# A change to a kernel

A Trainium2 kernel in Tile. Each change is traced through the code before it is run; then its result is given, and at the end why.

## The inputs

From the reference program:

~~~python
D_MODEL = 1024
BATCH = 1
SEQ = 512
DEPTH = 1
CHUNK = 64
Q_BLOCK = 128
SB_WIDTH = D_MODEL // 2
SB_HEAD_DIM = 64
SB_HEADS = SB_WIDTH // SB_HEAD_DIM
ML_WIDTH = D_MODEL - SB_WIDTH
ML_HEADS = 4
ML_HEAD_DIM = ML_WIDTH // ML_HEADS
MIX_WIDTH = SB_WIDTH + ML_WIDTH
CONV_WIDTH = 4
IN_SIZES = (SB_WIDTH, SB_WIDTH, SB_WIDTH, 2 * ML_WIDTH, ML_WIDTH, ML_WIDTH, ML_HEADS, ML_HEADS)
IN_WIDTH = 3 * SB_WIDTH + 4 * ML_WIDTH + 2 * ML_HEADS
PEER_HEADS = 8
PEER_NKEYS = 128
PEER_EXPERTS = PEER_NKEYS * PEER_NKEYS
PEER_TOPK = 16
PEER_QDIM = 256
PEER_HALF = PEER_QDIM // 2
PEER_TOKEN_BLOCK = 128
N_MOD = 6
EPS = 1e-6
DEPTH_2 = 2
N_META = 16
EPS_2 = 1e-5
N_A_LAYERS = DEPTH_2 // 2
N_B_LAYERS = DEPTH_2 - N_A_LAYERS
DIFF_HEAD_DIM = 64
DIFF_HEADS = D_MODEL // (2 * DIFF_HEAD_DIM)
DIFF_V_DIM = 2 * DIFF_HEAD_DIM
ROPE_THETA = 500000.0
ROT_DIM = DIFF_HEAD_DIM // 4
MLA_HEADS = D_MODEL // 64
MLA_NOPE = 64
MLA_ROPE = 32
MLA_V = 64
Q_LORA = 3 * D_MODEL // 8
CONV_W = 3
def setup_inputs(seed=0):
    out = dict(first_inputs(seed))
    for name, value in second_inputs(seed + 1).items():
        if name != "x":
            out[name + "_2"] = value
    return out
def setup_inputs(seed=0):
    import zlib
    import numpy as np
    out = dict(_drawn_inputs(seed))
    spreads = {}
    factors = {'g_norm1': 3.521,
     'b_igate': 64.0,
     'g_q_sb': 5.896,
     'g_k_sb': 5.667,
     'g_out_sb': 3.327,
     'g_out_ml': 4.29,
     'a_lambda_q1_2': 8.0,
     'a_sub_norm_2': 3.963,
     'kv_norm_2': 8.0,
     'kv_a_norm_2': 8.0,
     'b_attn_norm_2': 8.0,
     'b_q_a_norm_2': 8.0,
     'ffn_norm_2': 3.373,
     'ffn_conv_b_2': 8.0,
     'final_norm_2': 8.071}
    for name, (base, spread) in spreads.items():
        noise = np.random.default_rng([zlib.crc32(name.encode()), seed]).standard_normal(out[name].shape)
        drawn = base * np.exp(spread * noise) if base else spread * noise
        out[name] = __import__('jax').numpy.asarray(drawn.astype(out[name].dtype))
    for name, factor in factors.items():
        out[name] = (out[name] * factor).astype(out[name].dtype)
    return out
~~~

## The kernel

This version passes the check below. Parts that the changes do not touch are left out, as marked.

~~~python
import math
from contextlib import ExitStack, contextmanager
import numpy as np
import concourse.bass as bass
import concourse.tile as tile
from concourse import mybir
from concourse._compat import with_exitstack
F32 = mybir.dt.float32
BF = mybir.dt.bfloat16
FR = mybir.dt.float32r
I32 = mybir.dt.int32
U32 = mybir.dt.uint32
# ... lines 13 to 16 left out
P = 128
# ... lines 18 to 26 left out
PE_H, PE_K, PE_N = 8, 16, 128
NSEL = PE_H * PE_K
# ... lines 29 to 46 left out
NCAND = sum(n for _, n in PAIRS)
# ... lines 48 to 56 left out
class Stream:
# ... lines 58 to 61 left out
    def ahead(self, i):
        def fetch(last):
            while self.fetched < min(last + 1, len(self.items)):
# ... lines 65 to 67 left out
        def cut(last):
            while self.made < min(last + 1, len(self.items)):
# ... lines 70 to 109 left out
    def name(self, s):
        self.uid += 1
        return f"{s}_{self.uid}"
# ... lines 113 to 187 left out
class Block2:
# ... lines 189 to 256 left out
    def psum(self, **tags):
        with self.c.tc.tile_pool(reuse_waits="tile", name=self.c.name("ps2"), bufs=1, space=PSUM) as pool:
# ... lines 259 to 261 left out
        return self.ps.tile([P, 2, 512], F32, tag="big", bufs=self.tags["big"], name=self.c.name("big"))
    def bank(self, tag="bank"):
        return self.ps.tile([P, 512], F32, tag=tag, bufs=self.tags[tag], name=self.c.name(tag))
    def flush(self):
        while self.posts:
# ... lines 267 to 333 left out
        ps = {}
# ... lines 335 to 383 left out
        tiles = [self.bank() for _ in range(NB + 1)]
# ... lines 385 to 413 left out
        ps = self.bank("f")
# ... lines 415 to 469 left out
    def probs(self, pool, parts, b, scale, lam):
# ... lines 471 to 475 left out
        s = self.sm.tile([P, 2, 2], F32, tag="sum", bufs=4, name=c.name("sum"))
        ps = [pool.tile([P, L], F32, tag="prob", bufs=5, name=c.name("prob")) for _ in maps]
# ... lines 478 to 512 left out
    def pv(self, at, atm, vt, vm, c0, w, o):
# ... lines 514 to 520 left out
        tiles = [self.bank(tag) for _ in range(nm)]
# ... lines 522 to 555 left out
        made, at, late = {}, {}, iter(())
# ... lines 557 to 582 left out
                at[h] = (pool.tile([P, NB, S], F32, tag="at", name=self.c.name("at")),
                         pool.tile([META, S], F32, tag="atm", name=self.c.name("atm")))
# ... lines 585 to 598 left out
    def diff(self, entry, xh, xl, start, started):
        c, nc, t, tc = self.c, self.c.nc, self.c.t, self.c.tc
        with ExitStack() as ctx:
# ... lines 602 to 655 left out
            def finish(h, at, atm):
                ps = self.bank("o")
                self.pv(at, atm, vt, vm, h * P, P, ps)
# ... lines 659 to 742 left out
    def mla(self, entry, xh, xl, yh, yl, drop):
        c, nc, t, tc = self.c, self.c.nc, self.c.t, self.c.tc
        with ExitStack() as ctx:
# ... lines 746 to 791 left out
                return (wk.tile([P, 3, L], F32, tag="at", name=c.name("lraw")),
                        wk.tile([P, L], F32, tag="lacc", name=c.name("lacc")))
# ... lines 794 to 854 left out
            def finish(h, at, atm):
# ... lines 856 to 859 left out
                self.pv(at, atm, vt, vm, h * 64, 64, ps[r0:r0 + 64])
# ... lines 861 to 899 left out
    def final(self, out):
        c, nc = self.c, self.c.nc
        with c.tc.tile_pool(reuse_waits="tile", name="fin", bufs=4) as pool:
# ... lines 903 to 928 left out
def block2(c, out, before, dbg=None):
# ... lines 930 to 960 left out
class Block1:
    def __init__(self, c, ctx):
# ... lines 963 to 965 left out
        self.dram = ctx.enter_context(tc.tile_pool(reuse_waits="tile", name="dram", bufs=1, space=bass.MemoryType.DRAM))
# ... lines 967 to 969 left out
    def psum(self, **tags):
        with self.c.tc.tile_pool(reuse_waits="tile", name=self.c.name("ps1"), bufs=1, space=PSUM) as pool:
# ... lines 972 to 975 left out
        return self.ps.tile(shape, F32, tag=tag, bufs=self.tags[tag], name=self.c.name(tag))
    def modulation(self, tiles, slots, ahead=2):
# ... lines 978 to 1001 left out
        nc.tensor.matmul(ps, lhsT=c.ones, rhs=sq, start=k == 0, stop=k == KD - 1)
# ... lines 1003 to 1022 left out
    def start(self, wk, hh, hl, q, k, vs, gq, stack):
# ... lines 1024 to 1062 left out
        self.crow = self.dram.tile([1, D], F32, name="crow")
# ... lines 1064 to 1110 left out
        tiles = [self.bank() for _ in range(NB)]
# ... lines 1112 to 1363 left out
    def mlstm(self, m2, wk, big, hh, hl, vm, ym, qk, og, rows, identb, closing):
# ... lines 1365 to 1456 left out
        def add():
            while adds:
# ... lines 1459 to 1484 left out
            def slot(i):
                return wk.tile([P, 1280], F32, tag=("su", "sp")[i % 2], name=c.name("wada"))
            mods = self.modulation(list(range(24, 32)), slot)
            tiles = [self.bank() for _ in range(NB)]
            for k0 in range(0, KD, 2):
                wh, wl = w.take(("v", k0))
                for kk in range(k0, k0 + 2):
                    s0 = slice((kk - k0) * 512, (kk - k0 + 1) * 512)
                    for b in range(NB):
                        sl = slice(b * P, (b + 1) * P)
                        c.mm3(tiles[b], hh[:, kk, sl], hl[:, kk, sl], wh[:, s0], wl[:, s0], kk == 0, kk == KD - 1)
                    if kk < 2:
                        for _ in range(3 - 2 * kk):
                            next(closing, None)
                        next(row, None)
                    next(mods)
                if k0 == 4:
                    biases()
            next(mods)
            mh = big.tile([P, KD, S], FR, tag="hh", name="mh")
            ml = big.tile([P, KD, S], FR, tag="hl", name="ml")
            for i in range(4):
                c.split(mh[:, i], ml[:, i], ym[:, i])
                nc.scalar.copy(vm[:, i], tiles[i])
        with self.psum(z=1, bank=5):
            x, em = weights(0)
            z = qk_scores(0)
            fill(1)
            late = iter(())
            def weigh():
                pw = wk.tile([P, 1280], F32, tag="sp", name=c.name("mp"))
                nc.vector.tensor_tensor(out=pw, in0=z[:, :1280], in1=x, op=ALU.mult)
                return pw
            pw = weigh()
            for h in range(ML_H):
                add()
                e0, p0 = em, pw
                if h + 1 < ML_H:
                    x, em = weights(h + 1)
                    z = qk_scores(h + 1)
                if h < 1:
                    fill(1)
                if h < ML_H - 1:
                    next(late, None)
                den, num = self.bank(), self.bank()
                for dst in (den, num):
                    for s in range(NB):
                        lhs = c.ones if dst is den else vm[:, s, h * P:(h + 1) * P]
                        mm(dst[:, s * P:], lhsT=lhs, rhs=p0[:, off[s]:off[s] + wid[s]], start=s == 0, stop=s == NB - 1)
                if h + 1 < ML_H:
                    pw = weigh()
                    last, late = late, head(h, num, den, e0)
                else:
                    next(late)
                    last, late = late, head(h, num, den, e0)
                next(late)
                fill(1)
                next(last, None)
            add()
            fill(1)
            next(late)
            mods = self.modulation(list(range(32, 40)), slot)
            fill(8)
            next(late)
            add()
        with self.psum(bank=7, norm=1):
            pn = self.bank("norm")
            for m in range(KD):
                if m % 2 == 0:
                    hi, lo = w.take(("b", m // 2))
                last = project("b", 4, m, hi, lo)
                next(mods)
                if m:
                    self.square(pn, m - 1)
                last()
            next(mods)
            self.wq = {i: w.take(("q", i)) for i in range(2)}
            self.square(pn, KD - 1)
            self.rstd = c.rstd(self.sm, pn, [P, S], D, EPS1, "prstd", self.st, bufs=2)
    def peer(self):
# ... lines 1565 to 1570 stand in the diff
        TD = ND * P
        with ExitStack() as ctx:
            big = ctx.enter_context(tc.tile_pool(reuse_waits="tile", name="pe", bufs=1))
            up = ctx.enter_context(tc.tile_pool(reuse_waits="tile", name="up", bufs=2))
            gep = [ctx.enter_context(tc.tile_pool(reuse_waits="tile", name="ge", bufs=STAGES[0]))]
            pu = ctx.enter_context(tc.tile_pool(reuse_waits="tile", name="pu", bufs=2, space=PSUM))
            hh = big.tile([P, KD, S], FR, name="phh")
            hl = big.tile([P, KD, S], FR, name="phl")
            tok = big.tile([P, D], F32, name="tok")
            gate = big.tile([P, NB, NSEL], F32, name="gate")
# ... lines 1581 to 1587 stand in the diff
            def fetch_u(last):
                for u in range(ahead_u["fetch"], min(last + 1, P)):
                    pool = spare(u)
                    uraw[u] = c.fetch(t["ut"][u], D, pool, 2 if pool is up else 3)
                    ahead_u["fetch"] = u + 1
            def cut_u(last):
                for u in range(ahead_u["cut"], min(last + 1, P)):
                    ucut[u] = c.cut(uraw.pop(u), D, spare(u), ahead_u["by"], u == 0)
                    ahead_u["cut"] = u + 1
            def u_chunks(u):
                hi, lo = ucut.pop(u)
                ps = pu.tile([P, 512], F32, tag="u", name=c.name("u"))
                for k in range(KD):
                    c.mm3(ps[:, :TD], hi[:, k * P:(k + 1) * P], lo[:, k * P:(k + 1) * P],
                          hh[:, k, P:], hl[:, k, P:], k == 0, k == KD - 1)
                    if k % 2 == 1 and k < KD - 1:
# ... lines 1604 to 1615 stand in the diff
                    else:
                        fetch_u(min(u + 4, LATE + 1))
                        cut_u(min(u + 3, LATE - (u < LATE - 1)))
                    for x in u_chunks(u):
                        if late is not None:
                            late()
                        late = x
                        yield
                late()
                yield
            fill = Filler(ahead())
            with tc.manual_schedule():
                fetch_u(1)
                cut_u(0)
                self.route(hh, hl, tok, gate, ef, fill)
                nc.vector.tensor_copy(idx, ef[:, 0])
                gep.append(ctx.enter_context(tc.tile_pool(reuse_waits="tile", name="ge2", bufs=STAGES[1] - STAGES[0])))
                ahead_u["by"] = nc.vector
                scratch = self.gates(gate, ef, fill)
                fill.drain()
            gep.append(ctx.enter_context(tc.tile_pool(reuse_waits="tile", name="ge3", bufs=AHEAD - STAGES[1])))
            lp = ctx.enter_context(tc.tile_pool(reuse_waits="tile", name="pl", bufs=2))
            yg = right.enter_context(tc.tile_pool(reuse_waits="tile", name="yg", bufs=1, side="right")).tile([P, D], F32, name="yg")
            gpx = ctx.enter_context(ExitStack())
            gp = gpx.enter_context(tc.tile_pool(reuse_waits="tile", name="gath", bufs=GB))
            ctx.enter_context(self.psum(y=ND))
            yd = [self.bank("y", 2) for _ in range(ND)]
            act = lp.tile([P, NSEL], F32, tag="act", bufs=1, name="act")
            nc.vector.memset(yg, 0.0)
            IC = 4
            vraw, vcut, gts, act_in = {}, {}, {}, {}
            gath, dots = {}, []
            def load_g(n):
                if n * IC >= P:
                    return
                gt = gts[n] = lp.tile([P, TD // 32, IC, 32], F32, tag="gt", name=c.name("gt"))
                nc.sync.dma_start(gt.rearrange("p g i x -> p g (i x)"),
                                  scratch[:, :, n * IC * 32:(n + 1) * IC * 32].rearrange("g j x -> j g x"))
# ... lines 1654 to 1663 stand in the diff
                                        in0=ge.pop(i).rearrange("p (g x) -> p g x", x=32),
                                        in1=gts[i // IC][:, :, i % IC, :], op=ALU.mult)
                vcut[i] = c.cut(vraw.pop(i), D)
                c.split(ph, pl, pv)
                act_in[i] = ph, pl
            def gather(k):
                if k < NSEL:
                    g = gath[k] = gp.tile([P, 2 * D], F32, tag="g", name=c.name("g"))
                    nc.gpsimd.indirect_dma_start(out=g, out_offset=None, in_=t["uv"],
                                                 in_offset=bass.IndirectOffsetOnAxis(ap=idx[:, k:k + 1], axis=0))
            def dot(k):
                j = lp.tile([P, D], BF, tag="junk", bufs=1, name=c.name("junk"))
                nc.vector.scalar_tensor_tensor(out=j, in0=gath[k][:, :D], scalar=1.0, in1=tok, op0=ALU.mult,
                                               op1=ALU.mult, accum_out=act[:, k:k + 1])
                dots.append(k)
            def axpy():
                for k in dots:
                    cf = lp.tile([P, 1], F32, tag="cf", name=c.name("cf"))
                    nc.scalar.activation(cf, act[:, k:k + 1], AF.Gelu)
                    nc.vector.tensor_tensor(out=cf, in0=cf, in1=gate[:, 0, k:k + 1], op=ALU.mult)
                    nc.vector.scalar_tensor_tensor(out=yg, in0=gath.pop(k)[:, D:], scalar=cf, in1=yg,
                                                   op0=ALU.mult, op1=ALU.add)
                    gather(k + GB)
                dots.clear()
            def u_tile(u):
                for late in u_chunks(u):
                    pass
                return late
            def gate2():
                cs = gp.tile([P, 2 * D], F32, tag="g", name=c.name("cs"))[:, :D]
                nc.sync.dma_start(cs, self.crow.to_broadcast([P, D]))
                raw = {}
                def load(j):
                    if j < 48:
                        raw[j] = gp.tile([P, 2, D], F32, tag="g", name=c.name("wada"))
                        nc.sync.dma_start(raw[j], t["w_ada"][j:j + 2].rearrange("m p x -> p m x"))
                load(40)
                load(42)
                for j in range(40, 48, 2):
                    yield
                    for e in range(2):
                        x = lp.tile([P, D], BF, tag="junk", bufs=1, name=c.name("junk"))
                        nc.vector.scalar_tensor_tensor(out=x, in0=raw[j][:, e], scalar=1.0, in1=cs, op0=ALU.mult,
                                                       op1=ALU.mult, accum_out=self.mod[:, j + e:j + e + 1])
                        yield
                    load(j + 4)
                nc.vector.tensor_tensor(out=self.mod[:, 40:48], in0=self.mod[:, 40:48], in1=c.col("b_ada", 40, 8),
# ... lines 1711 to 1745 stand in the diff
                    for b in range(ND):
                        sl = slice(b * P, (b + 1) * P)
                        for n in range(2):
                            c.mm3(yd[b][:, n], ph[:, sl], pl[:, sl], vh[:, n * 512:(n + 1) * 512],
                                  vl[:, n * 512:(n + 1) * 512], i == 0, i == P - 1)
                for _ in last:
                    pass
                c.stream.ahead(0)
                axpy()
            gpx.close()
            with tc.manual_schedule():
                yp = right.enter_context(tc.tile_pool(reuse_waits="tile", name="ys", bufs=1, side="right"))
                ys = [yg] + [yp.tile([P, D], F32, name=c.name("ys")) for _ in range(ND)]
                for n in range(2):
                    for b in range(ND):
                        nc.scalar.copy(ys[b + 1][:, n * 512:(n + 1) * 512], yd[b][:, n])
        def finish(m, bank):
            if m is None:
                right.close()
                return
            pt = bank()
            for b in range(NB):
                nc.tensor.transpose(pt[:, b * P:(b + 1) * P], ys[b][:, m * P:(m + 1) * P], c.ident)
            x = self.xT[:, m]
            nc.vector.scalar_tensor_tensor(out=x, in0=pt, scalar=self.mod[:, 40 + m:41 + m], in1=x,
                                           op0=ALU.mult, op1=ALU.add)
        return finish
    def top(self, pool, vals, idx, src):
        c, v = self.c, self.c.nc.vector
        n = src.shape[2]
        rest = pool.tile([P, NB, P], F32, tag="rest", bufs=1, name=c.name("rest"))[:, :, :n]
        for b in range(NB):
            v.max(out=vals[:, b, 0:8], in_=src[:, b])
        for b in range(NB):
            v.max_index(idx[:, b, 0:8], vals[:, b, 0:8], src[:, b])
        for b in range(NB):
            v.match_replace(out=rest[:, b], in_to_replace=vals[:, b, 0:8], in_values=src[:, b], imm_value=-3.0e38)
        for b in range(NB):
            v.max(out=vals[:, b, 8:16], in_=rest[:, b])
        for b in range(NB):
            v.max_index(idx[:, b, 8:16], vals[:, b, 8:16], rest[:, b])
    def route(self, hh, hl, tok, gate, ef, fill):
        c, nc, t, tc = self.c, self.c.nc, self.c.t, self.c.tc
        with ExitStack() as ctx:
            pre = self.sm = ctx.enter_context(tc.tile_pool(reuse_waits="tile", name="pre", bufs=2))
            ctx.enter_context(self.psum(bank=6))
            wraw = {}
            def fetch(i):
                if i < 16:
                    wraw[i] = c.fetch(t["w_q"][i], D)
            fetch(2)
            sk = pre.tile([P, 16, P], F32, tag="subk", bufs=1, name="subk")
            nc.sync.dma_start(sk, t["sub_keys"])
            wcut = self.wq
            h2t = pre.tile([P, KD, P], F32, tag="h2t", bufs=1, name="h2t")
            self.modulated(self.rstd, "g2", 24, 32, hh, hl, h2t, 4)
            iota = pre.tile([P, NCAND, PE_K], BF, tag="iota", bufs=1, name="iota")
            nc.gpsimd.iota(iota, pattern=[[1, NCAND], [0, PE_K]], base=0, channel_multiplier=0,
                           allow_small_or_imprecise_dtypes=True)
            bv = pre.tile([P, NB, PE_H, PE_K], F32, tag="bv", bufs=1, name="bv")
            ef4 = ef.rearrange("p b (h k) -> p b h k", k=PE_K)
            tops = {}
            gsh = [P, NB * PE_H, PE_K]
            b3 = bv.rearrange("p b h k -> p (b h) k")
            g3 = gate.rearrange("p b (h k) -> p (b h) k", k=PE_K)
            def exps():
                nc.vector.tensor_tensor(out=g3, in0=b3, in1=b3[:, :, 0:1].to_broadcast(gsh), op=ALU.subtract)
                nc.scalar.activation(g3, g3, AF.Exp)
            def score(i, qt):
                pq = self.bank()
                for b in range(NB):
                    nc.tensor.matmul(pq[:, b * P:(b + 1) * P], lhsT=qt[:, b * P:(b + 1) * P], rhs=sk[:, i],
                                     start=b == 0, stop=True, skip_group_check=True)
                sc = pre.tile([P, NB, P], F32, tag="mt", bufs=4, name=c.name("sc"))
                nc.scalar.copy(sc, pq.rearrange("p (b x) -> p b x", x=P))
                def tail():
                    ts = pre.tile([P, NB, PE_K], F32, tag="ts", bufs=4, name=c.name("ts"))
                    ti = pre.tile([P, NB, PE_K], U32, tag="ti", name=c.name("ti"))
                    self.top(pre, ts, ti, sc)
                    tf = pre.tile([P, NB, PE_K], F32, tag="tf", bufs=4, name=c.name("tf"))
# ... lines 1826 to 1828 left out
            def merge(h):
# ... lines 1830 to 1832 left out
                for dst, x, y in ((cv, s0, s1), (ci, f0, f1)):
                    o = a = 0
                    while a < PE_K:
                        n = PAIRS[a][1]
                        na = sum(1 for _, m in PAIRS if m == n)
# ... lines 1838 to 1910 left out
    def gates(self, gate, ef, fill):
        c, nc, tc = self.c, self.c.nc, self.c.tc
        ND = NB - 1
        TG = 32
        NG = ND * P // TG
        IH, IL = 8, 16
        scratch = self.dram.tile([NG, P, P * TG], F32, name="gscratch")
        with ExitStack() as ctx:
            gb = ctx.enter_context(tc.tile_pool(reuse_waits="tile", name="gb", bufs=2))
            ctx.enter_context(self.psum(bank=6))
            coln = gb.tile([P, P], F32, tag="coln", bufs=1, name="coln")
            nc.gpsimd.iota(coln, pattern=[[1, P]], base=0, channel_multiplier=0,
                           allow_small_or_imprecise_dtypes=True)
            ei = gb.tile([P, ND, NSEL], I32, tag="oa", bufs=3, name="ei")
            ij = gb.tile([P, 3, ND, NSEL], I32, tag="stage", name="ij")
            fj = gb.tile([P, 3, ND, NSEL], F32, tag="stage", name="fj")
            nc.vector.tensor_copy(ei, ef[:, 1:])
            nc.vector.tensor_scalar(ij[:, 0], ei, 11, None, op0=ALU.logical_shift_right)
            nc.vector.tensor_scalar(ij[:, 1], ei, 7, IL - 1, op0=ALU.logical_shift_right, op1=ALU.bitwise_and)
            nc.vector.tensor_scalar(ij[:, 2], ei, PE_N - 1, None, op0=ALU.bitwise_and)
            nc.vector.tensor_copy(fj, ij)
            colt = gb.tile([P, 4, ND * P], F32, tag="colt", bufs=1, name="colt")
            for e in (3, 0, 1, 2):
                pt = self.bank()
                for b in range(ND):
                    src = gate[:, 1 + b] if e == 3 else fj[:, e, b]
                    nc.tensor.transpose(pt[:, b * P:(b + 1) * P], src, c.ident)
                nc.scalar.copy(colt[:, e], pt[:, :ND * P])
            sh = [P, 4, P]
            fill.pull(4)
            row = coln.unsqueeze(1).to_broadcast(sh)
            NQ = ND * P // 4
            PER = TG // 4
            hot, cold, parts = {}, {}, {}
            def digits(g):
                if g >= NG:
                    return
                k = slice(g * TG, (g + 1) * TG)
                hi = gb.tile([P, TG, IH], F32, tag="hi", name=c.name("hi"))
                lo = gb.tile([P, TG, IL], BF, tag="lo", name=c.name("lo"))
                for x, e, n in ((hi, 0, IH), (lo, 1, IL)):
                    nc.vector.tensor_tensor(out=x, in0=coln[:, :n].unsqueeze(1).to_broadcast([P, TG, n]),
                                            in1=colt[:, e, k].unsqueeze(2).to_broadcast([P, TG, n]), op=ALU.is_equal)
                nc.vector.tensor_tensor(out=hi, in0=hi, in1=colt[:, 3, k].unsqueeze(2).to_broadcast([P, TG, IH]),
                                        op=ALU.mult)
                parts[g] = hi, lo
            def weighed(n):
                if n >= NQ:
                    return
                hi, lo = (x[:, 4 * (n % PER):4 * (n % PER) + 4] for x in parts[n // PER])
                s4 = [P, 4, IH, IL]
                a = hot[n] = gb.tile(sh, F32, tag="oa", bufs=3, name=c.name("oa"))
                nc.vector.tensor_tensor(out=a.rearrange("p e (h l) -> p e h l", l=IL),
                                        in0=hi.unsqueeze(3).to_broadcast(s4), in1=lo.unsqueeze(2).to_broadcast(s4),
                                        op=ALU.mult)
            def plain(n):
                if n >= NQ:
                    return
                k = 4 * n
                b = cold[n] = gb.tile(sh, F32, tag="ob", bufs=4, name=c.name("ob"))
                if n % 4 == 1:
                    for e in range(4):
                        nc.scalar.activation(b[:, e], coln, AF.Abs, scale=-1.0, bias=colt[:, 2, k + e:k + e + 1])
                    nc.scalar.activation(b, b, AF.Relu, bias=1.0, scale=-1.0)
                else:
                    nc.vector.tensor_tensor(out=b, in0=row, in1=colt[:, 2, k:k + 4].unsqueeze(2).to_broadcast(sh),
                                            op=ALU.is_equal)
            digits(0)
            for n in range(3):
                plain(n)
            weighed(0)
            weighed(1)
            for n in range(NQ):
                g, q = divmod(n, PER)
                if q == PER // 2:
                    digits(g + 1)
                plain(n + 3)
                weighed(n + 2)
                if q == 0:
                    st = gb.tile([P, P, TG], F32, tag="stage", name=c.name("stage"))
                ps = self.bank()
                a, b = hot.pop(n), cold.pop(n)
                for e in range(4):
                    nc.tensor.matmul(ps[:, e * P:(e + 1) * P], lhsT=b[:, e], rhs=a[:, e], start=e == 0, stop=True,
                                     skip_group_check=True)
# ... lines 1996 to 2001 stand in the diff
    with ExitStack() as ctx:
        b = Block1(c, ctx)
        b.mixer()
        return b.peer()
def _blk(w, m):
    k, n = w.shape
    return w.reshape(k // P, P, n // m, m).transpose(2, 1, 0, 3).reshape(n // m, P, (k // P) * m)
def _fm(v):
    return v.reshape(-1, P).T
def _rope_tables():
    pos = np.arange(L, dtype=np.float32)
    def angles(theta, half):
        inv = (1.0 / (np.float32(theta) ** (np.arange(half, dtype=np.float32) / half))).astype(np.float32)
        return (pos[None, :] * inv[:, None]).astype(np.float32)
    out = np.zeros((4, P, L), np.float32)
    a = angles(500000.0, 8)
    out[0] = 1.0
    for m in range(2):
        for j in range(2):
            r = slice(m * 64 + j * 8, m * 64 + j * 8 + 8)
            out[0, r] = np.cos(a)
            out[1, r] = np.sin(a) * (1 if j else -1)
    a = angles(10000.0, 16)
    for m in range(4):
        for j in range(2):
            r = slice(m * 32 + j * 16, m * 32 + j * 16 + 16)
            out[2, r] = np.cos(a)
            out[3, r] = np.sin(a) * (1 if j else -1)
    return out
def _chunk_mask():
    out = np.zeros((2, NB, L), np.float32)
    for b in range(NB):
        s = META + b * P
        out[0, b, s:s + 64] = 1.0
        out[1, b, s + 64:s + P] = NEG
    return out
def _params(cols):
    par = np.zeros((P, _NCOL), np.float32)
    for name, v in cols.items():
        o, n = _COLS[name]
        par[:v.shape[0], o:o + n] = v
    return par
def _layout2(i):
    cols = {
        "an": _fm(i["a_attn_norm_2"]), "asub": _fm(i["a_sub_norm_2"]), "kvn": _fm(i["kv_norm_2"]),
        "kva": _fm(i["kv_a_norm_2"]), "bn": _fm(i["b_attn_norm_2"]), "bqa": _fm(i["b_q_a_norm_2"]),
        "fn": _fm(i["ffn_norm_2"]), "fcw": _fm(i["ffn_conv_w_2"]), "fcb": _fm(i["ffn_conv_b_2"]),
        "fin": _fm(i["final_norm_2"]),
    }
    qkv, ukv, uq = i["a_w_qkv_2"][0], i["kv_w_ukv_2"], i["b_w_uq_2"][0]
    ukv = ukv.reshape(KVL, ML2_H, 128)
    uq = uq.reshape(QL, ML2_H, NOPE + RP)
    rope_w = np.zeros((D, P), np.float32)
    rope_w[:, 64:96] = i["kv_w_dkv_2"][:, KVL:]
    f_in = []
    for l in range(2):
        a = _blk(i["ffn_w_in_2"][l], P)
        f_in.append(np.stack([a[:NF], a[NF:]], 1).reshape(2 * NF, P, D))
    arrays = {
        "a_qk": _blk(qkv[:, :2 * D], P), "a_v": _blk(qkv[:, 2 * D:], 512), "a_o": _blk(i["a_w_o_2"][0], P),
        "f_in": np.stack(f_in),
        "f_out": np.stack([np.stack([_blk(i["ffn_w_out_2"][l][g * FG * P:(g + 1) * FG * P], P)
                                     for g in range(2)]) for l in range(2)]),
        "kv_c": _blk(i["kv_w_dkv_2"][:, :KVL], P), "kv_r": _blk(rope_w, P),
        "kv_k": _blk(ukv[:, :, :NOPE].reshape(KVL, D), P), "kv_v": _blk(ukv[:, :, NOPE:].reshape(KVL, D), 512),
        "b_dq": _blk(i["b_w_dq_2"][0], P), "b_un": _blk(uq[:, :, :NOPE].reshape(QL, D), P),
        "b_ur": _blk(uq[:, :, NOPE:].reshape(QL, ML2_H * RP), P), "b_o": _blk(i["b_w_o_2"][0], P),
        "lam": np.concatenate([i[f"a_lambda_{n}_2"][0] for n in ("q1", "k1", "q2", "k2")])[None],
        "metaT": i["meta_tokens_2"].T,
        "rope": _rope_tables(),
        "mask": _chunk_mask(),
    }
    return arrays, cols
def _layout1(i):
    w = i["w_in"][0]
    gif = np.zeros((D, 36), np.float32)
    gif[:, 0:4] = w[:, 3584:3588]
    gif[:, 32:36] = w[:, 3588:3592]
    cols = {
        "b_ada": _fm(i["b_ada"]), "g1": _fm(i["g_norm1"]), "g2": _fm(i["g_norm2"]), "conv": _fm(i["conv_w"]),
# ... lines 2082 to 2125 left out
~~~

## The check

Each version is built for the chip and then run in the instruction-level simulator with its race detector on. The run must end, and the outputs must be finite and agree with the reference within bounds. A version can fail by a data race, a semaphore race, a deadlock, NaN or inf, wrong values, a read of memory that it has not written, or a refusal by the build. The simulator fills memory that was never written with NaN and refuses most reads of bytes that still belong to an earlier tile. Tile gives a tile its slot at its first write; tiles of one tag take their slots in the order in which the code first writes them, while other ready work may be reordered; a deadlock over slots is found when the kernel is built.

## Change 1, to the kernel above

~~~diff
--- before.py
+++ after.py
@@ -1565,6 +1565,8 @@
         c, nc, t, tc = self.c, self.c.nc, self.c.t, self.c.tc
         STAGES = (23, 24, 27)
         AHEAD = STAGES[-1]
+        SPILL = 18
+        BEFORE = SPILL + STAGES[1]
         GB = 3
         right = ExitStack()
         ND = NB - 1
@@ -1581,7 +1583,8 @@
             ef = big.tile([P, NB, NSEL], F32, name="ef")
             idx = big.tile([P, NSEL], I32, name="idx")
             ge, uraw, ucut = {}, {}, {}
-            EARLY, LATE = 14, STAGES[1] - 1
+            EARLY, LATE = 14, BEFORE - 1
+            spilled = self.dram.tile([SPILL, P, TD], F32, name="gespill")
             ahead_u = {"fetch": 0, "cut": 0, "by": nc.gpsimd}
             def spare(u):
                 return c.wp if EARLY + 2 <= u < LATE and u % 2 else up
@@ -1604,12 +1607,16 @@
                         yield
                 yield lambda: gelu(u, ps)
             def gelu(u, ps):
-                pool = gep[sum(u % AHEAD >= n for n in STAGES)]
-                ge[u] = pool.tile([P, TD], F32, tag="ge", name=c.name("ge"))
-                nc.scalar.activation(ge[u], ps[:, :TD], AF.Gelu)
+                r = max(u - SPILL, 0) % AHEAD
+                g = gep[sum(r >= n for n in STAGES)].tile([P, TD], F32, tag="ge", name=c.name("ge"))
+                nc.scalar.activation(g, ps[:, :TD], AF.Gelu)
+                if u < SPILL:
+                    nc.scalar.dma_start(spilled[u], g)
+                else:
+                    ge[u] = g
             def ahead():
                 late = None
-                for u in range(STAGES[1]):
+                for u in range(BEFORE):
                     if u < EARLY:
                         fetch_u(u + 2)
                         cut_u(u + 1)
@@ -1654,10 +1661,14 @@
             def fetch(i):
                 if i < P:
                     vraw[i] = c.fetch(t["uv"][i * P:(i + 1) * P, D:], D)
+            def reload(i):
+                if i < SPILL:
+                    ge[i] = lp.tile([P, TD], F32, tag="pv", name=c.name("pv"))
+                    nc.sync.dma_start(ge[i], spilled[i])
             def prepare(i):
                 if i >= P:
                     return
-                pv = lp.tile([P, TD], F32, tag="pv", name=c.name("pv"))
+                pv = ge[i] if i < SPILL else lp.tile([P, TD], F32, tag="pv", name=c.name("pv"))
                 ph = lp.tile([P, TD], FR, tag="ph", name=c.name("ph"))
                 pl = lp.tile([P, TD], FR, tag="pl", name=c.name("pl"))
                 nc.vector.tensor_tensor(out=pv.rearrange("p (g x) -> p g x", x=32),
@@ -1711,35 +1722,41 @@
                                         op=ALU.add)
                 yield
             with tc.manual_schedule():
-                for u in range(STAGES[1], AHEAD):
+                for u in range(BEFORE, SPILL + AHEAD):
                     fetch_u(u + 2)
                     cut_u(u + 1)
                     u_tile(u)()
-                    if u == STAGES[1]:
+                    if u == BEFORE:
                         for i in range(3):
                             fetch(i)
                 load_g(0)
                 for k in range(GB):
                     gather(k)
                 load_g(1)
+                reload(0)
+                reload(1)
                 prepare(0)
-                done = 0
+                done = due = 0
                 for i in range(P):
                     fetch(i + 3)
                     axpy()
                     prepare(i + 1)
-                    fetch_u(i + AHEAD + 2)
-                    cut_u(i + AHEAD + 1)
+                    reload(i + 2)
+                    both = SPILL <= i < P - AHEAD
+                    if both:
+                        fetch_u(i + AHEAD + 2)
+                        cut_u(i + AHEAD + 1)
                     if (i + 1) % IC == 0:
                         load_g((i + 1) // IC + 1)
-                    while done < min(NSEL, (i + 1) * 5 // 4):
+                    due += 17 if both else 6
+                    while done < min(NSEL, due // 12):
                         dot(done)
                         done += 1
-                    if i == P - 24:
+                    if i == P - 14:
                         last = gate2()
-                    if i >= P - 24 and i % 2:
+                    if i >= P - 14:
                         next(last, None)
-                    if i + AHEAD < P:
+                    if both:
                         u_tile(i + AHEAD)()
                     ph, pl = act_in.pop(i)
                     vh, vl = vcut.pop(i)
@@ -1996,6 +2013,7 @@
                 nc.scalar.copy(st[:, :, q * 4:q * 4 + 4], ps.rearrange("p (e x) -> p x e", x=P))
                 if q == PER - 1:
                     nc.scalar.dma_start(scratch[g], st.rearrange("p a b -> p (a b)"))
+                if q < 7:
                     fill.pull(1)
         return scratch
 def block1(c):
~~~

### Trace

1. The hunks, in order.
 - Constants: SPILL = 18, BEFORE = 18 + 24 = 42.
 - LATE goes from 23 to 41, and a DRAM tile `spilled` [18, 128, 384] F32 is added. `spare` therefore gives odd u from 17 to 39 to `c.wp`.
 - `gelu`: slot index from `max(u - SPILL, 0) % AHEAD`. For u < 18 the tile goes to DRAM from the scalar queue. `ahead` runs 42 tiles.
 - `reload(i)`: a "pv" tile filled by a sync DMA. `prepare` works in place on it for i < 18.
 - Main loop: pre-loop over 42..44, u work only for 18 <= i < 101, a new `due` count for dots, and gate2 started at i = 114.
 - `gates`: `fill.pull(1)` for q < 7, not only once per group.

2. Is every u computed once? `ahead` gives 0..41, `range(BEFORE, SPILL + AHEAD)` gives 42, 43, 44. The loop gives i + 27 for i = 18..100, that is 45..127. Every u from 0 to 127 appears once.

3. Does `gep[...]` index a pool that exists? For u = 0..17, r = 0, so pool 0. For u = 18..40, r = 0..22, so pool 0. For u = 41, r = 23, which gives pool 1 ("ge2"). For u = 42..44, r = 24..26, pool 2 ("ge3"). Pool 1 is appended after `route`. The old code reached it at u = 23, so pulls inside route stayed below that, and u = 41 comes later still. Pool 2 is appended after `fill.drain()`, before 42. Each index exists when used.

4. Do the 23 slots of pool 0 suffice? Tiles 0..17 are spilled and 18..40 are kept. Tile 23 needs the slot of tile 0, freed by the completion of `nc.scalar.dma_start(spilled[0], g)`, emitted long before. Tiles 24..40 take those of 1..17. All 23 are then live: 18..40. Tile 45 is made at i = 18, and `ge.pop(18)` ran in `prepare(18)` at i = 17. Tile 127 at i = 100 needs the slot of 100, popped at i = 99. Pools 1 and 2 agree, since u and u - 27 share r. No slot wait points forward.

5. The spill DMA reads a tile that the same engine has just written. The Trainium skill's VectorE and PSUM pages warn that program order is not completion. The tile is tracked, so the DMA gets a wait on the activation. The queue holds it until the gelu ends, and the gelu depends on matmuls already emitted. That is not a cycle.

6. Who writes `spilled[i]` before `reload(i)`? The DMA for u = i, within `ahead`, drained before the main loop. The skill page on DMA says queues do not order one DMA against another that reads its bytes, and that a completion semaphore is needed. Writer (scalar) and reader (sync) both name one tile of `self.dram`, whose accesses Tile records, as with `scratch`. Shapes are [128, 384] on both sides. The variable `spilled` and name "gespill" differ from `crow` and `scratch`. The tile is 18 * 128 * 384 * 4 = 3.5 MB of HBM.

7. "pv" has 2 slots. `reload(0)`, `reload(1)` fill both, and `prepare(0)` multiplies in place and splits tile 0. At i = 0, `prepare(1)` runs, then `reload(2)` waits for the split of tile 0, already emitted. At i = 15, `reload(17)` takes the slot of 15, split in `prepare(15)` at i = 14. At i = 16 `reload(18)` does nothing. At i = 17 `prepare(18)` takes a fresh "pv" in the slot of 16. `ge.pop(i)` and `pv` are then the same tile for i < 18. Output and input have the same access pattern, element for element, with no shifted overlap. Legal on VectorE.

8. Can the sync queue block itself? Its order per trip is fetch(i+3), reload(i+2), `fetch_u` where `both` holds, perhaps load_g, and from i = 114 the loads of gate2. `prepare(i+1)` needs vraw, reload and gts from earlier trips, all ahead on that queue. `load_g(2)` at i = 3 replaces gts[0], last read in `prepare(3)` at i = 2. No cycle.

9. Weight look-ahead in `ahead`, now to 41. At u = 20: fetch 24, cut 23. Cut tiles live are 20, 22 in `up` and 21, 23 in `c.wp`. Cut 23 needs at worst the slot of 19, whose matmuls are emitted. At u = 37: fetch 41 (`up`, slot of raw 38, cut at u = 35), cut 40. At u = 38: fetch 42, slot of raw 40, cut at u = 37. Cuts stay at 40 until u = 40, where 41 takes the slot of 38. At u = 42: fetch 43 and 44, cut 42 and 43; raw 44 waits for the cut of 42 on another engine, which depends on raw 42 already fetched. Cut 43 replaces 41, whose matmuls are done. LATE stays odd, so parities match those of 23.

10. Does `c.wp` collide with route or v fetches? Route shares it only for the early u, where `spare` is unchanged. The v fetches 0..2 come at u = 42, after raw 39 was cut at u = 36. The bodies of `c.fetch` and `c.cut` are left out, but their arguments keep the same form.

11. At the loop handover, u = 44 fetched 46 and cut 45. At i = 18 the code fetches 47, cuts 46 and multiplies 45. Between i = 0 and 17 nothing drops them.

12. Dots: `due` is 108 after i = 17 (9 dots), 1519 after i = 100 (126), 1537 at i = 103 (128). At most 2 per trip, against 3 gathers held. Each `axpy` issues k + 3, so dots `done` and `done + 1` always have a gather. Dot 127 is retired by `axpy` at i = 104.

13. gate2 takes "g" tiles at i = 114, all free after trip 104: cs, raw 40, raw 42. It has 4 * 3 + 1 = 13 yields, and 14 calls occur for i = 114..127. `load(44)` follows the two reads of raw 40. `last` is assigned at i = 114 before its first `next`, and the trailing loop over `last` still works.

14. `gates` pulls: NQ = 96, PER = 8, so 84 pulls plus 4, each within tiles of about 4 yields; `drain` takes any rest of 42 tiles. The PSUM total stays 2 ("pu") + 6 ("bank"). A pull after `nc.scalar.copy(st...)` only appends work with no dependence on the stage tile. The DMA of `st` still sits at q == 7. Both paths remain whole.

15. SBUF use gains no new tag or larger tile: g uses "ge", reload uses "pv". The riskiest new access is `reload` reading DRAM written from another queue, closed by the shared tracked tile `spilled`. The slots of pool 0 reused by u = 23..40 close by the DMA's recorded read. No fault follows from the printed lines; the left-out Filler, fetch and cut bodies leave a small doubt. The forecast is a pass.

Verdict before the run: it passes the check (chance of passing: 86 in 100).

### Result

The version passed the check. It also gave the right result on a Trainium2 chip.

## Why change 1 passed

A near version deadlocked:

~~~text
DeadlockException: Deadlock detected!
Tile wada_2777_14507 (needed by I-14508, InstDMACopy from kernel.py::1710) is waiting for a slot of tag 'g' of pool 'gath' (bufs=3); all of that tag's slots are held by cs_2776_14505, g_2740_14353, g_2756_14425.
If the tiles on a line above must be live at the same time, raise bufs= for their tag or give some of them another tag.
  line 2142, in kernel: out, = _launch(_body, arrays, [(D, S)])
  line 2125, in _launch: with tile.TileContext(nc) as tc:
~~~

From that version to this one:

~~~diff
--- before.py
+++ after.py
@@ -1749,6 +1749,6 @@
                     if (i + 1) % IC == 0:
                         load_g((i + 1) // IC + 1)
-                    due += 8 if both else 3
-                    while done < min(NSEL, due // 6):
+                    due += 17 if both else 6
+                    while done < min(NSEL, due // 12):
                         dot(done)
                         done += 1
~~~

Tag `g` in pool `gath` has `bufs=GB`, 3 slots, shared by the gathers and by the tiles of `gate2`. A gather slot is freed only after `axpy` has used a k that `dot(k)` put in `dots`. `gate2` starts at i = 114, and its first `next` takes `cs`, raw 40 and raw 42, so each of the three slots must be free by then, or be released by work that does not come behind `gate2`'s own reads.

Here `due` is 108 after i = 17, 1519 after i = 100 and 1537 at i = 103, so `done` reaches 128. The `axpy` at i = 104 retires the last gathers, ten trips early.

In the near version `due` is 54, then 718 after i = 100 (119 dots). At i = 113 it is 757, or 126 dots; 128 comes only at i = 117. At i = 114 the two gathers not yet used by `axpy`, 126 and 127, still hold slots. `cs` takes the third, and the first `wada` tile waits for an `axpy` written later in the `manual_schedule()` block: that of gather 126 comes at i = 116, behind the VectorE read of raw 40 that `gate2` writes at i = 115. The message shows this: `wada_2777_14507` waits while `cs_2776_14505`, `g_2740_14353` and `g_2756_14425` hold the slots. That build gave no program.

The deciding rule comes from the message (tiles live together need slots) and the code's order. The spill and reload also hold: both name `spilled`, which Tile tracks.

The trace in hindsight. The forecast was right. Steps 12 and 13 decided it: 126 dots after i = 100, 128 at i = 103, the last retired at i = 104, and all `g` slots free when `gate2` starts at i = 114. Those counts recompute exactly, and the near version's deadlock is the case they exclude. Step 3 leans on left-out lines of `route` for how many tiles it pulls, step 10 on the bodies of `c.fetch` and `c.cut`, and step 14 on the body of `Filler`. The run settles these doubts for this version, and the chip result supports the spill and reload there too.

To carry over. When a change alters the rate at which a loop consumes buffers whose tag a later phase shares, count the trip at which the last buffer is released and compare it with the trip at which that phase takes its first slots.
